# A change to a kernel

A Trainium2 kernel in Tile for eight cores. Each change is traced through the code before it is run; then its result is given, and at the end why.

## The inputs

From the reference program:

~~~python
D_MODEL = 1024
BATCH = 1
SEQ = 4096
DEPTH = 1
POOL_WIDTH = 256
POOL_GROUPS = 4
POOL_WINDOWS = (2, 4, 8, 16)
CONV_WIDTH = 256
CONV_KERNEL = 31
HEAD_DIM = 64
N_Q_HEADS = 8
N_KV_HEADS = 2
Q_PER_KV = N_Q_HEADS // N_KV_HEADS
ATTN_WIDTH = N_Q_HEADS * HEAD_DIM
KV_WIDTH = N_KV_HEADS * HEAD_DIM
WINDOW = 128
BLOCK = 128
D_MIX = POOL_WIDTH + CONV_WIDTH + ATTN_WIDTH
D_IN = 2 * POOL_WIDTH + 3 * CONV_WIDTH + 2 * ATTN_WIDTH + 2 * KV_WIDTH
EPS = 1e-6
kernel_name = "hybrid_pool_conv_swa_block"
_drawn_inputs = setup_float32
def setup_float32(seed: int = 0) -> dict:
    key = jax.random.key(0)
    ks = jax.random.split(key, 14)
    f32 = jnp.float32
    gw = POOL_WIDTH // POOL_GROUPS
    x = jax.random.normal(ks[0], (BATCH, SEQ, D_MODEL), f32)
    ln_g = 1.0 + 0.05 * jax.random.normal(ks[1], (DEPTH, D_MODEL), f32)
    w_in = jax.random.normal(ks[2], (DEPTH, D_MODEL, D_IN), f32) * D_MODEL ** -0.5
    pool_w = jax.random.normal(ks[3], (DEPTH, POOL_GROUPS, gw, gw), f32) * gw ** -0.5
    pool_scale = 0.5 + 0.05 * jax.random.normal(ks[4], (DEPTH, POOL_WIDTH), f32)
    conv_dw = jax.random.normal(ks[5], (DEPTH, CONV_KERNEL, CONV_WIDTH), f32) * CONV_KERNEL ** -0.5
    conv_b = 0.02 * jax.random.normal(ks[6], (DEPTH, CONV_WIDTH), f32)
    conv_ln_g = 1.0 + 0.05 * jax.random.normal(ks[7], (DEPTH, CONV_WIDTH), f32)
    conv_ln_b = 0.02 * jax.random.normal(ks[8], (DEPTH, CONV_WIDTH), f32)
    conv_pw = jax.random.normal(ks[9], (DEPTH, CONV_WIDTH, CONV_WIDTH), f32) * CONV_WIDTH ** -0.5
    attn_sinks = 0.5 * jax.random.normal(ks[10], (DEPTH, N_Q_HEADS), f32)
    w_out = jax.random.normal(ks[11], (DEPTH, D_MIX, D_MODEL), f32) * D_MIX ** -0.5
    final_g = 1.0 + 0.05 * jax.random.normal(ks[12], (D_MODEL,), f32)
    return {"x": x, "ln_g": ln_g, "w_in": w_in, "pool_w": pool_w, "pool_scale": pool_scale,
            "conv_dw": conv_dw, "conv_b": conv_b, "conv_ln_g": conv_ln_g, "conv_ln_b": conv_ln_b,
            "conv_pw": conv_pw, "attn_sinks": attn_sinks, "w_out": w_out, "final_g": final_g}
def setup_float32(seed=0):
    import zlib
    import numpy as np
    out = dict(_drawn_inputs(seed))
    spreads = {}
    factors = {'ln_g': 2.748,
     'pool_scale': 4.61,
     'conv_b': 8.0,
     'conv_ln_g': 5.353,
     'conv_ln_b': 31.468,
     'attn_sinks': 18.457}
    for name, (base, spread) in spreads.items():
        noise = np.random.default_rng([zlib.crc32(name.encode()), seed]).standard_normal(out[name].shape)
        drawn = base * np.exp(spread * noise) if base else spread * noise
        out[name] = __import__('jax').numpy.asarray(drawn.astype(out[name].dtype))
    for name, factor in factors.items():
        out[name] = (out[name] * factor).astype(out[name].dtype)
    return out
def setup_inputs():
    return {k: jnp.asarray(v).astype(jnp.bfloat16) for k, v in setup_float32(0).items()}
~~~

## The kernel

This version passes the check below.

~~~python
from collections import deque
from contextlib import ExitStack
import ml_dtypes
import numpy as np
import concourse.bass as bass
from concourse import mybir
from concourse.libnrt import (
    PhysicalAddress,
    get_dma_mask_from_physical,
    logical_to_physical_core_id,
)
BF = mybir.dt.bfloat16
F32 = mybir.dt.float32
U8 = mybir.dt.uint8
ACT = mybir.ActivationFunctionType
ALU = mybir.AluOpType
AX = mybir.AxisListType
P = 128
D = 1024
KT = D // P
TOK = 512
NT = TOK // P
HALO = 128
HC = 30
HP = 16
EPS = 1e-6
NCORES = 8
POOL_WINDOWS = (2, 4, 8, 16)
GROUPS = ((0, 3), (3, 4))
def input_shard_spec():
    return {}
def _slope(h):
    return 2.0 ** (-8.0 * (h + 1) / 8)
def _consts():
    i = np.arange(P)[:, None]
    j = np.arange(P)[None, :]
    ident = np.eye(P, dtype=np.float32)
    pat32 = (np.arange(P)[:, None] % 32 == np.arange(32)[None, :]).astype(np.float32)
    mcur_t = (i <= j).astype(np.float32)
    augl = np.zeros((P, P), np.float32)
    auglm = np.zeros((P, P), np.float32)
    augr = np.zeros((P, 2, 2 * P), np.float32)
    s = np.arange(2 * P)
    for g in range(2):
        for jh in range(2):
            r = 32 * (2 * g + jh)
            augl[r] = -np.arange(P)
            augl[r + 1] = 1.0
            auglm[r + 2] = 1.0
            for jl in range(2):
                sl = _slope(2 * (2 * jh + jl) + g)
                augr[r, jl] = sl
                augr[r + 1, jl] = sl * (s - P)
                augr[r + 2, jl] = np.where(s < P, -1e30, 0.0)
    tap = np.zeros((P, 12), np.float32)
    t = np.arange(32)[:, None]
    tap[:32, 0:4] = ((t % 4) == np.arange(4)[None, :]) & (t < 31)
    tap[:32, 4:12] = (t // 4) == np.arange(8)[None, :]
    cb = np.concatenate(
        [mcur_t, augl, auglm, augr.reshape(P, 4 * P), pat32, tap], axis=1
    ).astype(ml_dtypes.bfloat16)
    mk = (j <= i).astype(np.uint8)
    fl = np.zeros((NCORES, P, 4 + 32), np.float32)
    for c in range(NCORES):
        fl[c, :, 0] = 0.0 if c == 0 else 1.0
        fl[c, :, 1] = 1.0 if c == 0 else 0.0
        for t in range(2):
            for h in range(2):
                w = POOL_WINDOWS[2 * t + h]
                fl[c, 64 * h:64 * h + 64, 2 + t] = 1.0 / w
                tt = np.arange(16)
                corr = w / np.minimum(tt + 1.0, w) if c == 0 else np.ones(16)
                fl[c, 64 * h:64 * h + 64, 4 + 16 * t:20 + 16 * t] = corr
    return ident.astype(ml_dtypes.bfloat16), cb, mk, fl
def kernel(tc, ins, outs):
    nc = tc.nc
    out = outs[0]
    id_np, cb_np, mk_np, fl_np = _consts()
    id_d = nc.inline_tensor(id_np, name="c_id")
    cb_d = nc.inline_tensor(cb_np, name="c_bf16")
    mk_d = nc.inline_tensor(mk_np, name="c_mask")
    fl_d = nc.inline_tensor(fl_np, name="c_flags")
    x = ins["x"][0]
    w_in = ins["w_in"][0].rearrange("(k p) c -> p k c", p=P)
    w_out = ins["w_out"][0].rearrange("(k p) c -> p k c", p=P)
    pid = nc.sync.partition_id()
    es = ExitStack()
    cst = es.enter_context(tc.sbuf_pool(name="cst", bufs=1))
    wk = es.enter_context(tc.sbuf_pool(name="wk", bufs=2))
    ee = ExitStack()
    ep = ee.enter_context(tc.sbuf_pool(name="early", bufs=1))
    ps = es.enter_context(tc.psum_pool(name="ps", bufs=1))
    dr = es.enter_context(tc.tile_pool(name="dr", bufs=1, space=bass.MemoryType.DRAM))
    def mm(shape, dtype=F32):
        return ps.tile(shape, dtype, tag="mm", name="mm", bufs=3)
    mse = ExitStack()
    mse.enter_context(
        tc.manual_schedule(engines={mybir.EngineType.PE, mybir.EngineType.Pool, mybir.EngineType.SP})
    )
    warm = cst.tile([P, 1], F32, name="warm")
    nc.gpsimd.memset(warm[:], 0.0)
    nc.scalar.activation(warm[:], warm[:], ACT.Tanh)
    mhalf = cst.tile([P, 4], F32, name="mhalf")
    mwarm = cst.tile([P, 1], F32, name="mwarm")
    nc.gpsimd.memset(mhalf[:], -0.5)
    nc.gpsimd.memset(mwarm[:], 1.0)
    nc.gpsimd.tensor_tensor(mwarm[:], mwarm[:], mhalf[:, 0:1], ALU.pow)
    ident_t = cst.tile([P, P], BF, name="ident")
    nc.scalar.dma_start(out=ident_t[:], in_=id_d[:, :])
    ident = ident_t[:]
    lgr = cst.tile([KT, P], BF, name="lgr")
    nc.scalar.dma_start(out=lgr[:], in_=ins["ln_g"][0].rearrange("(k p) -> k p", p=P))
    prow = cst.tile([8, P], BF, name="prow")
    for i, nm_ in enumerate(("pool_scale", "conv_b", "conv_ln_g", "conv_ln_b")):
        nc.scalar.dma_start(
            out=prow[2 * i:2 * i + 2, :], in_=ins[nm_][0].rearrange("(k p) -> k p", p=P)
        )
    xt = [cst.tile([P, D], BF, name=f"x{t}") for t in range(NT + 1)]
    main0 = pid * TOK
    hrow = (pid * TOK + (4096 - HALO)) % 4096
    flg = cst.tile([P, 36], F32, name="flg")
    def loadx(t):
        r0 = hrow if t == 0 else main0 + (t - 1) * P
        nc.sync.dma_start(out=xt[t][:], in_=x[bass.ds(r0, P), :])
    W = {}
    def loadw(name, c0, n, parts=1):
        t = ep.tile([P, KT, n], BF, name=f"w_{name}")
        m = n // parts
        for i in range(parts):
            nc.sync.dma_start(
                out=t[:, :, i * m:i * m + m], in_=w_in[:, :, c0 + i * m:c0 + i * m + m]
            )
        W[name] = t
    for t in (1, 2, 3):
        loadx(t)
    loadw("q", 1280, 512, 2)
    loadx(0)
    nc.sync.dma_start(out=flg[:], in_=fl_d[bass.ds(pid, 1), :, :].rearrange("o p f -> (o p) f"))
    loadw("kv", 1792, 256)
    loadw("cb", 768, 256)
    loadx(4)
    loadw("ca", 512, 256)
    loadw("ga", 2048, 512, 2)
    loadw("up", 0, 256)
    loadw("gc", 1024, 256)
    loadw("gp", 256, 256)
    wo = cst.tile([P, KT, D], BF, name="wo")
    for hf in range(2):
        nc.sync.dma_start(
            out=wo[:, :, hf * 512:hf * 512 + 512], in_=w_out[:, :, hf * 512:hf * 512 + 512]
        )
    cb = cst.tile([P, cb_np.shape[1]], BF, name="cb")
    nc.gpsimd.dma_start(out=cb[:], in_=cb_d[:, :])
    mcurT = cb[:, 0:P]
    augl = cb[:, P:2 * P]
    auglm = cb[:, 2 * P:3 * P]
    augr = cb[:, 3 * P:7 * P].rearrange("p (j s) -> p j s", j=2)
    pat32 = cb[:, 7 * P:7 * P + 32]
    tap = cb[0:32, 7 * P + 32:7 * P + 44]
    mk = cst.tile([P, P], U8, name="mk")
    nc.gpsimd.dma_start(out=mk[:], in_=mk_d[:, :])
    snk = cst.tile([P, 8], BF, name="snk")
    nc.gpsimd.dma_start(out=snk[:], in_=ins["attn_sinks"][0:1, :].to_broadcast([P, 8]))
    TH = 544
    h_all = ep.tile([P, 2, TH], BF, name="h_all")
    for _, t1 in GROUPS:
        c = HC + t1 * P
        nc.gpsimd.memset(h_all[:, :, c:c + 1], 0.0)
    dwr = cst.tile([32, 256], BF, name="dwr")
    nc.gpsimd.memset(dwr[:], 0.0)
    plw = ep.tile([P, 2, P], BF, name="plw")
    nc.gpsimd.memset(plw[:], 0.0)
    pwt = cst.tile([P, 2, 256], BF, name="pwt")
    fg = cst.tile([P, D], BF, name="fg")
    def late_loads():
        nc.gpsimd.dma_start(out=dwr[0:31, :], in_=ins["conv_dw"][0])
        nc.gpsimd.dma_start(out=pwt[:], in_=ins["conv_pw"][0].rearrange("(k p) c -> p k c", p=P))
        for h in range(2):
            nc.gpsimd.dma_start(
                out=plw[64 * h:64 * h + 64, :, 64 * h:64 * h + 64],
                in_=ins["pool_w"][0].rearrange("(t h) c d -> h c t d", h=2)[h],
            )
        nc.gpsimd.dma_start(
            out=fg[:], in_=ins["final_g"].rearrange("(o d) -> o d", o=1).to_broadcast([P, D])
        )
    def rsqrt(dst, src):
        n = dst.shape[-1]
        v = wk.tile([P, n], F32, name="rsv", bufs=4)
        nc.gpsimd.tensor_scalar(v[:], src, EPS, None, ALU.add)
        nc.gpsimd.tensor_tensor(dst, v[:], mhalf[:, 0:n], ALU.pow)
    par = cst.tile([P, 40], F32, name="par")
    lngf = par[:, 0:8]
    lg_ps = ps.tile([P, 8], BF, tag="pt", name="pt")
    nc.tensor.transpose(lg_ps[:], lgr[:], ident[0:KT, 0:KT])
    nc.vector.tensor_copy(lngf, lg_ps[:])
    ssq = cst.tile([P, 8], F32, name="ssq")
    rst = cst.tile([P, 8], F32, name="rst")
    xT = ep.tile([P, KT, TOK + HALO], BF, name="xT")
    def norm_a(t):
        junk = wk.tile([P, D], BF, name="junk", bufs=1)
        nc.scalar.activation(
            junk[:], xt[t][:], ACT.Square, scale=1.0 / 32, accum_out=ssq[:, t:t + 1]
        )
        rsqrt(rst[:, t:t + 1], ssq[:, t:t + 1])
        if t == 0:
            nc.gpsimd.tensor_tensor(rst[:, 0:1], rst[:, 0:1], flg[:, 0:1], ALU.mult)
        xn = wk.tile([P, D], BF, name="xn")
        nc.vector.tensor_scalar(xn[:], xt[t][:], rst[:, t:t + 1], None, ALU.mult)
        return xn
    def norm_b(t, xn):
        tp = mm([P, KT, P], BF)
        for k in range(KT):
            nc.tensor.transpose(tp[:, k, :], xn[:, k * P:(k + 1) * P], ident)
        nc.vector.tensor_tensor(
            xT[:, :, t * P:(t + 1) * P],
            tp[:],
            lngf.rearrange("p (k o) -> p k o", o=1).to_broadcast([P, KT, P]),
            ALU.mult,
        )
    pscf = par[:, 16:18]
    cvbf = par[:, 10:12]
    clgf = par[:, 12:14]
    clbf = par[:, 14:16]
    clgh = par[:, 20:22]
    clbh = par[:, 22:24]
    nsnk = par[:, 24:32]
    augl0 = cst.tile([P, P], BF, name="augl0")
    def params():
        pr_ps = ps.tile([P, 8], BF, tag="pt", name="pt")
        nc.tensor.transpose(pr_ps[:], prow[:], ident[0:8, 0:8])
        nc.vector.tensor_copy(par[:, 8:16], pr_ps[:])
        nc.vector.tensor_scalar(par[:, 16:24], par[:, 8:16], 0.5, None, ALU.mult)
        nc.vector.tensor_scalar(
            nsnk.rearrange("p (g j) -> p g j", g=2), snk[:].rearrange("p (j g) -> p g j", g=2),
            -1.0, None, ALU.mult,
        )
        nc.vector.scalar_tensor_tensor(augl0[:], auglm, flg[:, 1:2], augl, ALU.mult, ALU.add)
    lw = ep.tile([32, 8, 4, 32], BF, name="lw")
    dmat = ep.tile([P, 64, 32], BF, name="dmat")
    dsb = ep.tile([P, 8, 8], F32, name="dsb")
    def build_taps1():
        nc.gpsimd.tensor_tensor(
            lw[:],
            dwr[:].rearrange("s (g o c) -> s g o c", g=8, o=1).to_broadcast([32, 8, 4, 32]),
            tap[:, 0:4].rearrange("s (a j b) -> s a j b", a=1, b=1).to_broadcast([32, 8, 4, 32]),
            ALU.mult,
        )
    def build_taps2():
        dps = mm([P, 8, 8])
        for g in range(8):
            nc.tensor.matmul(
                dps[:, g, :], lw[:, g].rearrange("s j c -> s (j c)"), tap[:, 4:12],
                start=True, stop=True,
            )
        nc.scalar.mul(dsb[:], dps[:], 0.5)
        nc.gpsimd.tensor_tensor(
            dmat[:],
            dsb[:].rearrange("p g (m o) -> p (g m) o", o=1).to_broadcast([P, 64, 32]),
            pat32.rearrange("p (o c) -> p o c", o=1).to_broadcast([P, 64, 32]),
            ALU.mult,
        )
    def proj(o, name, c, sl):
        for k in range(KT):
            nc.tensor.matmul(
                o, W[name][:, k, c * P:(c + 1) * P], xT[:, k, sl],
                start=(k == 0), stop=(k == KT - 1),
            )
    bg = deque()
    def tick():
        if bg:
            bg.popleft()()
    def flush():
        while bg:
            tick()
    def proj_many(name, cs, sl, evac):
        n = sl.stop - sl.start
        per = max(1, 512 // n)
        for i in range(0, len(cs), per):
            part = cs[i:i + per]
            tick()
            o = mm([P, len(part), n])
            for a, c in enumerate(part):
                proj(o[:, a, :], name, c, sl)
            evac(o, part[0], len(part))
    def tsl(g, halo=0):
        t0, t1 = GROUPS[g]
        return slice(HALO + t0 * P - (halo if g == 0 else 0), HALO + t1 * P)
    hdr = dr.tile([256, TH], BF, name="hdr")
    hr = []
    def conv_in(g):
        t0, t1 = GROUPS[g]
        sl = tsl(g, HC)
        n = sl.stop - sl.start
        o0 = sl.start - (HALO - HC)
        ni = (t1 - t0) * P + 28
        h = ep.tile([P, 8, ni], BF, name=f"hr{g}")
        hr.append(h)
        per = min(2, max(1, 512 // n))
        for c0 in range(0, 2, per):
            tick()
            b_ps = mm([P, per, n])
            for a in range(per):
                proj(b_ps[:, a, :], "cb", c0 + a, sl)
            tb = wk.tile([P, 512], F32, name="th")
            tbv = tb[:, 0:per * n].rearrange("p (m n) -> p m n", m=per)
            nc.scalar.activation(tbv, b_ps[:], ACT.Tanh, scale=0.5)
            tick()
            a_ps = mm([P, per, n])
            for a in range(per):
                proj(a_ps[:, a, :], "ca", c0 + a, sl)
            nc.vector.scalar_tensor_tensor(
                h_all[:, c0:c0 + per, o0:o0 + n], tbv, 1.0, a_ps[:], ALU.add, ALU.mult
            )
        r0 = t0 * P
        w0 = 0 if g == 0 else o0
        w1 = r0 + ni + 3
        for ct in range(2):
            nc.sync.dma_start(out=hdr[ct * P:(ct + 1) * P, w0:w1], in_=h_all[:, ct, w0:w1])
        for ct in range(2):
            for jt in range(4):
                nc.sync.dma_start(
                    out=h[32 * jt:32 * jt + 32, 4 * ct:4 * ct + 4, :],
                    in_=hdr[ct * P:(ct + 1) * P, r0 + jt:r0 + jt + ni].rearrange(
                        "(g c) i -> c g i", c=32
                    ),
                )
    kT = cst.tile([P, TOK + HALO], BF, name="kT")
    kS = cst.tile([P, TOK + HALO], BF, name="kS")
    vt = cst.tile([P, NT + 1, P], BF, name="vt")
    vd = cst.tile([P, NT, P], BF, name="vd")
    qT = cst.tile([P, 4, TOK], BF, name="qT")
    def kv_in(g):
        t0, t1 = GROUPS[g]
        sl = tsl(g, HALO)
        n = sl.stop - sl.start
        k_ps = mm([P, n])
        proj(k_ps[:], "kv", 0, sl)
        nc.vector.tensor_copy(kT[:, sl], k_ps[:])
        nc.scalar.copy(kS[64:128, sl], k_ps[0:64, :])
        nc.scalar.copy(kS[0:64, sl], k_ps[64:128, :])
        a, b = sl.start // P, sl.stop // P
        v_ps = mm([P, b - a, P])
        for t in range(a, b):
            for k in range(KT):
                nc.tensor.matmul(
                    v_ps[:, t - a, :], xT[:, k, t * P:(t + 1) * P], W["kv"][:, k, P:2 * P],
                    start=(k == 0), stop=(k == KT - 1),
                )
        nc.scalar.mul(vt[:, a:b, :], v_ps[:], 0.5)
        nc.vector.tensor_tensor(
            vd[:, t0:t1, :], vt[:, t0 + 1:t1 + 1, :], vt[:, t0:t1, :], ALU.subtract
        )
    def q_in(g, cs):
        t0, t1 = GROUPS[g]
        def ev(o, c, m):
            nc.scalar.mul(qT[:, c:c + m, t0 * P:t1 * P], o[:], 0.125)
        proj_many("q", cs, tsl(g), ev)
    yT = cst.tile([P, KT, TOK], BF, name="yT")
    sga = cst.tile([P, 4, TOK], BF, name="sga")
    sgc = cst.tile([P, 2, TOK], BF, name="sgc")
    sgp = cst.tile([P, 2, TOK], BF, name="sgp")
    def gate(name, dst, g, cs):
        t0, t1 = GROUPS[g]
        def ev(o, c, m):
            n = (t1 - t0) * P
            th = wk.tile([P, 512], F32, name="th")
            tv = th[:, 0:m * n].rearrange("p (m n) -> p m n", m=m)
            nc.scalar.activation(tv, o[:], ACT.Tanh, scale=0.5)
            nc.vector.scalar_tensor_tensor(
                dst[:, c:c + m, t0 * P:t1 * P], tv, 1.0, o[:], ALU.add, ALU.mult
            )
        proj_many(name, cs, tsl(g), ev)
    PN = {}
    def attn_scores(b):
        sp = [ps.tile([P, 4, 2 * P], F32, tag=f"S{g}", name=f"S{g}") for g in range(2)]
        al = augl0[:] if b == 0 else augl
        for jl in range(2):
            for jh in range(2):
                j = 2 * jh + jl
                for g in range(2):
                    nc.tensor.matmul(
                        sp[g][:, j, :],
                        qT[64 * g:64 * g + 64, j, b * P:(b + 1) * P],
                        (kT if jh == g else kS)[64 * g:64 * g + 64, b * P:(b + 2) * P],
                        start=True, stop=False,
                    )
            for jh in range(2):
                j = 2 * jh + jl
                for g in range(2):
                    r = 32 * (2 * g + jh)
                    nc.tensor.matmul(
                        sp[g][:, j, :], al[r:r + 32, :], augr[r:r + 32, jl, :],
                        start=False, stop=True, tile_position=(r, 0),
                    )
        mx = wk.tile([P, 8], F32, name="mx")
        nm = wk.tile([P, 8], F32, name="nm")
        es_ = wk.tile([P, 8], F32, name="es")
        pr = wk.tile([P, 8, P], BF, name="pr")
        sm = wk.tile([P, 8], F32, name="sm")
        def part1(g):
            m = sp[g][:, :, 0:P]
            h0 = 4 * g
            nc.vector.copy_predicated(
                m, mk[:].rearrange("p (o j) -> p o j", o=1).to_broadcast([P, 4, P]),
                sp[g][:, :, P:2 * P],
            )
            nc.vector.tensor_reduce(mx[:, h0:h0 + 4], m, AX.X, ALU.max)
            nc.vector.scalar_tensor_tensor(
                nm[:, h0:h0 + 4], mx[:, h0:h0 + 4], -1.0, nsnk[:, h0:h0 + 4], ALU.mult, ALU.min
            )
        def part2(g):
            h0 = 4 * g
            for h in range(4):
                nc.scalar.activation(
                    pr[:, h0 + h, :], sp[g][:, h, 0:P], ACT.Exp,
                    bias=nm[:, h0 + h:h0 + h + 1], accum_out=sm[:, h0 + h:h0 + h + 1],
                )
        def step1():
            part1(0)
            part1(1)
            part2(0)
        def fin():
            nc.vector.tensor_tensor(es_[:], nm[:], nsnk, ALU.subtract)
            nc.scalar.activation(es_[:], es_[:], ACT.Exp)
            nc.vector.tensor_tensor(sm[:], sm[:], es_[:], ALU.add)
            nc.vector.reciprocal(sm[:], sm[:])
            pn = wk.tile([P, 8, P], BF, name="pn")
            for h in range(8):
                nc.vector.tensor_scalar(pn[:, h, :], pr[:, h, :], sm[:, h:h + 1], None, ALU.mult)
            PN[b] = pn
        bg.extend((step1, lambda: part2(1), fin))
    PT = {}
    def attn_tr(b):
        pn = PN.pop(b)
        pt_ps = ps.tile([P, 8, P], BF, tag="pt", name="pt")
        for h in range(8):
            nc.tensor.transpose(pt_ps[:, h, :], pn[:, h, :], ident)
        pt = wk.tile([P, 8, P], BF, name="pt")
        nc.scalar.copy(pt[:], pt_ps[:])
        pc = wk.tile([P, 8, P], BF, name="pc")
        nc.vector.tensor_tensor(
            pc[:], pt[:], mcurT.rearrange("p (o j) -> p o j", o=1).to_broadcast([P, 8, P]), ALU.mult
        )
        PT[b] = (pt, pc)
    def attn_pv(b):
        pt, pc = PT.pop(b)
        pv = mm([P, 4, P])
        for kv in range(2):
            for i, (src, v) in enumerate(((pt, vt), (pc, vd))):
                for g in range(2):
                    nc.tensor.matmul(
                        pv[64 * g:64 * g + 64, 2 * kv:2 * kv + 2, :],
                        v[:, b, 64 * kv:64 * kv + 64],
                        src[:, 4 * g + 2 * kv:4 * g + 2 * kv + 2, :],
                        start=(i == 0), stop=(i == 1),
                    )
        bs = slice(b * P, (b + 1) * P)
        nc.vector.tensor_tensor(yT[:, 4:8, bs], pv[:], sga[:, :, bs], ALU.mult)
    u_all = ep.tile([P, 2, HP + TOK], F32, name="u_all")
    dif = cst.tile([P, 2, TOK], BF, name="dif")
    NM = max(b - a for a, b in GROUPS) * P
    def pool_in(g):
        t0, t1 = GROUPS[g]
        sl = tsl(g, HP)
        o0 = sl.start - (HALO - HP)
        def ev(o, c, m):
            nc.scalar.copy(u_all[:, c:c + m, o0:o0 + sl.stop - sl.start], o[:])
        proj_many("up", [0, 1], sl, ev)
        n = (t1 - t0) * P
        L = HP + n
        u = u_all[:, :, t0 * P:t0 * P + L]
        s2 = ep.tile([P, 2, HP + NM], F32, name="s2")
        s4 = ep.tile([P, HP + NM], F32, name="s4")
        s8 = ep.tile([P, HP + NM], F32, name="s8")
        F = ep.tile([P, 2, NM], F32, name="poolF")
        add = lambda o, a, b: nc.gpsimd.tensor_tensor(o, a, b, ALU.add)
        lo, hi = slice(0, 64), slice(64, 128)
        m0 = HP
        for ct in range(2):
            add(s2[:, ct, 1:L], u[:, ct, 1:L], u[:, ct, 0:L - 1])
        nc.gpsimd.tensor_copy(F[lo, 0, 0:n], s2[lo, 0, m0:L])
        add(F[hi, 0, 0:n], s2[hi, 0, m0:L], s2[hi, 0, m0 - 2:L - 2])
        add(s4[:, 3:L], s2[:, 1, 3:L], s2[:, 1, 1:L - 2])
        add(s8[:, 7:L], s4[:, 7:L], s4[:, 3:L - 4])
        nc.gpsimd.tensor_copy(F[lo, 1, 0:n], s8[lo, m0:L])
        add(F[hi, 1, 0:n], s8[hi, m0:L], s8[hi, m0 - 8:L - 8])
        if g == 0:
            nc.gpsimd.tensor_tensor(
                F[:, :, 0:16], F[:, :, 0:16], flg[:, 4:36].rearrange("p (t i) -> p t i", t=2), ALU.mult
            )
        def diff():
          for ct in range(2):
            nc.vector.scalar_tensor_tensor(
                dif[:, ct, t0 * P:t1 * P], F[:, ct, 0:n], flg[:, 2 + ct:3 + ct], u[:, ct, HP:L],
                ALU.mult, ALU.subtract,
            )
        DIFF[g] = diff
    DIFF = {}
    def pool_out(g):
        t0, t1 = GROUPS[g]
        sl = slice(t0 * P, t1 * P)
        for ct in range(2):
            p_ps = mm([P, (t1 - t0) * P])
            nc.tensor.matmul(p_ps[:], plw[:, ct, :], dif[:, ct, sl], start=True, stop=True)
            nc.vector.scalar_tensor_tensor(
                yT[:, ct, sl], p_ps[:], pscf[:, ct:ct + 1], sgp[:, ct, sl], ALU.mult, ALU.mult
            )
    cvo = cst.tile([P, 2, TOK], BF, name="cvo")
    hn = cst.tile([P, NT, 256], BF, name="hn")
    hs = cst.tile([P, 2, TOK], BF, name="hs")
    def conv_taps(g):
        t0, t1 = GROUPS[g]
        n = (t1 - t0) * P
        for ct in range(2):
            c_ps = mm([P, n])
            for m in range(8):
                for gq in range(4):
                    q = 4 * ct + gq
                    nc.tensor.matmul(
                        c_ps[32 * gq:32 * gq + 32, :],
                        dmat[:, 8 * q + m, :],
                        hr[g][:, q, 4 * m:4 * m + n],
                        start=(m == 0), stop=(m == 7),
                        tile_position=(0, 32 * gq),
                    )
            nc.scalar.activation(
                cvo[:, ct, t0 * P:t1 * P], c_ps[:], ACT.Identity, bias=cvbf[:, ct:ct + 1]
            )
    def conv_norm1(g):
        t0, t1 = GROUPS[g]
        m = t1 - t0
        ct_ps = mm([P, m, 256], BF)
        for t in range(m):
            for ct in range(2):
                nc.tensor.transpose(
                    ct_ps[:, t, ct * P:(ct + 1) * P], cvo[:, ct, (t0 + t) * P:(t0 + t + 1) * P], ident
                )
        st = wk.tile([P, m, 6], F32, name=f"st{g}", bufs=1)
        mv = wk.tile([P, m, 2], F32, name=f"mv{g}", bufs=1)
        rs = wk.tile([P, m], F32, name=f"rs{g}", bufs=1)
        for t in range(m):
            nc.vector.bn_stats(st[:, t, :], ct_ps[:, t, :])
            nc.vector.bn_aggr(mv[:, t, :], st[:, t, :])
        rsqrt(rs[:], mv[:, :, 1])
        for t in range(m):
            nc.vector.tensor_scalar(
                hn[:, t0 + t, :], ct_ps[:, t, :], mv[:, t, 0:1], rs[:, t:t + 1],
                ALU.subtract, ALU.mult,
            )
    def conv_norm2(g):
        t0, t1 = GROUPS[g]
        m = t1 - t0
        n = m * P
        n_ps = mm([P, 2, n], BF)
        for ct in range(2):
            for t in range(m):
                nc.tensor.transpose(
                    n_ps[:, ct, t * P:(t + 1) * P], hn[:, t0 + t, ct * P:(ct + 1) * P], ident
                )
        for ct in range(2):
            th = wk.tile([P, 512], F32, name="th")
            z = wk.tile([P, 512], F32, name="z", bufs=1)
            nc.scalar.activation(
                th[:, 0:n], n_ps[:, ct, :], ACT.Tanh,
                bias=clbh[:, ct:ct + 1], scale=clgh[:, ct:ct + 1],
            )
            nc.vector.tensor_scalar(
                z[:, 0:n], n_ps[:, ct, :], clgf[:, ct:ct + 1], clbf[:, ct:ct + 1], ALU.mult, ALU.add
            )
            nc.vector.scalar_tensor_tensor(
                hs[:, ct, t0 * P:t1 * P], th[:, 0:n], 1.0, z[:, 0:n], ALU.add, ALU.mult
            )
    def conv_out(g):
        t0, t1 = GROUPS[g]
        sl = slice(t0 * P, t1 * P)
        for dt in range(2):
            o_ps = mm([P, (t1 - t0) * P])
            for ct in range(2):
                nc.tensor.matmul(
                    o_ps[:], pwt[:, ct, dt * P:(dt + 1) * P], hs[:, ct, sl],
                    start=(ct == 0), stop=(ct == 1),
                )
            nc.vector.scalar_tensor_tensor(
                yT[:, 2 + dt, sl], o_ps[:], 0.25, sgc[:, dt, sl], ALU.mult, ALU.mult
            )
    ot = [cst.tile([P, D], BF, name=f"ot{t}") for t in range(NT)]
    KORD = [4, 5, 6, 7, 0, 1, 2, 3]
    def out_proj(t):
        xo = wk.tile([P, D], F32, name="xo")
        fss = wk.tile([P, 2], F32, name="fss")
        frs = wk.tile([P, 1], F32, name="frs")
        for hf in range(2):
            o_ps = mm([P, 512])
            hsl = slice(hf * 512, hf * 512 + 512)
            for i, k in enumerate(KORD):
                nc.tensor.matmul(
                    o_ps[:], yT[:, k, t * P:(t + 1) * P], wo[:, k, hsl],
                    start=(i == 0), stop=(i == KT - 1),
                )
            nc.vector.tensor_tensor(xo[:, hsl], o_ps[:], xt[t + 1][:, hsl], ALU.add)
            junk = wk.tile([P, D], BF, name="junk", bufs=1)
            nc.scalar.activation(
                junk[:, 0:512], xo[:, hsl], ACT.Square, scale=1.0 / 32, accum_out=fss[:, hf:hf + 1]
            )
        nc.gpsimd.tensor_tensor(fss[:, 0:1], fss[:, 0:1], fss[:, 1:2], ALU.add)
        rsqrt(frs[:], fss[:, 0:1])
        nc.vector.scalar_tensor_tensor(ot[t][:], xo[:], frs[:], fg[:], ALU.mult, ALU.mult)
    recv = []
    pid0 = pid == 0
    def send(cc, w, rest=False):
        for arm in tc.SwitchCoreId([mybir.EngineType.Pool], n=128):
            rank = arm.logical % NCORES
            base = arm.logical - rank
            masks = {}
            for r in range(1, NCORES):
                src = logical_to_physical_core_id(base + r, arm.node_id_4, trn_type="TRN2")
                dst = logical_to_physical_core_id(base, arm.node_id_4, trn_type="TRN2")
                masks[r] = get_dma_mask_from_physical(src, dst)
            if rank == 0:
                if w == 0:
                    cc.wait_entry_barrier(synchronizes=[r[:] for r in recv])
                inc = sum(bin(m).count("1") for m in masks.values())
                cc.wait_inc(cc.sems[w], inc, acquire=[recv[w][:]])
            else:
                pa = PhysicalAddress.from_phys(dst, node_id=arm.node_id_4)
                cc.remote_dma(
                    recv[w][:, rank - 1, :], ot[w][:],
                    remote_sem=cc.sems[w], pid=pa.pnc, routing_id=pa.rid,
                    dma_engine_mask=masks[rank],
                )
        nc.sync.dma_start(out=out[0][w * P:(w + 1) * P, :], in_=ot[w][:], cond=pid0)
        nc.sync.dma_start(
            out=out[0].rearrange("(r t) d -> t r d", r=NCORES)[w * P:(w + 1) * P, 1:NCORES, :],
            in_=recv[w][:],
            cond=pid0,
        )
    A, B = 0, 1
    x1 = norm_a(1)
    x2 = norm_a(2)
    norm_b(1, x1)
    x3 = norm_a(3)
    norm_b(2, x2)
    norm_b(3, x3)
    x0 = norm_a(0)
    q_in(A, [0])
    norm_b(0, x0)
    x4 = norm_a(4)
    q_in(A, [1])
    norm_b(4, x4)
    late_loads()
    build_taps1()
    q_in(A, [2, 3])
    params()
    kv_in(A)
    attn_scores(0)
    conv_in(A)
    build_taps2()
    flush()
    attn_scores(1)
    gate("ga", sga, A, [0])
    attn_tr(0)
    gate("ga", sga, A, [1, 2])
    flush()
    attn_scores(2)
    gate("ga", sga, A, [3])
    attn_tr(1)
    attn_pv(0)
    pool_in(A)
    flush()
    attn_pv(1)
    gate("gc", sgc, A, [0])
    attn_tr(2)
    gate("gc", sgc, A, [1])
    attn_pv(2)
    gate("gp", sgp, A, [0, 1])
    conv_taps(A)
    conv_in(B)
    conv_norm1(A)
    kv_in(B)
    q_in(B, [0, 1, 2, 3])
    attn_scores(3)
    gate("ga", sga, B, [0, 1, 2, 3])
    DIFF[A]()
    conv_norm2(A)
    tick()
    pool_in(B)
    pool_out(A)
    gate("gc", sgc, B, [0, 1])
    conv_out(A)
    flush()
    gate("gp", sgp, B, [0, 1])
    conv_taps(B)
    out_proj(0)
    attn_tr(3)
    conv_norm1(B)
    DIFF[B]()
    pool_out(B)
    attn_pv(3)
    ee.close()
    rp = es.enter_context(tc.sbuf_pool(name="rp", bufs=1, reuse_waits="tile"))
    recv.extend(rp.tile([P, NCORES - 1, D], BF, name=f"recv{w}") for w in range(NT))
    with tc.collective(
        replica_groups=[list(range(NCORES))], shared_outs=[r[:] for r in recv], sems=NT
    ) as cc:
        send(cc, 0)
        out_proj(1)
        conv_norm2(B)
        send(cc, 1)
        out_proj(2)
        conv_out(B)
        send(cc, 2)
        out_proj(3)
        send(cc, 3)
    mse.close()
    es.close()
~~~

## The check

Each version is built for the chip and then run in the instruction-level simulator with its race detector on. The run must end, and the outputs must be finite and agree with the reference within bounds. A version can fail by a data race, a semaphore race, a deadlock, NaN or inf, wrong values, a read of memory that it has not written, or a refusal by the build. The simulator fills memory that was never written with NaN and refuses most reads of bytes that still belong to an earlier tile. Tile gives a tile its slot at its first write; tiles of one tag take their slots in the order in which the code first writes them, while other ready work may be reordered; a deadlock over slots is found when the kernel is built. The race detector takes semaphore waits and drains, with what follows from them, as order. Queue order serves between TensorE's matmuls and transposes, except in the row-tile case below; on another engine it does not order a compute instruction's write after an earlier compute instruction's read, whatever the distance. It also counts as data races, when nothing orders them, two engines on one PSUM bank and 32-partition quadrant, reads included; two matmuls from different row tiles of one tiling mode into one bank and quadrant; and two Pool instructions in which different Q7 cores both read or both write the same 16 partitions, the cores being counted from each operand's start partition. A wait on an engine's compute instruction covers its earlier compute instructions. Most reads of SBUF or PSUM bytes last written under another tensor's name are refused, padding included.

## Change 1, to the kernel above

~~~diff
--- before.py
+++ after.py
@@ -95,7 +95,7 @@
         return ps.tile(shape, dtype, tag="mm", name="mm", bufs=3)
     mse = ExitStack()
     mse.enter_context(
-        tc.manual_schedule(engines={mybir.EngineType.PE, mybir.EngineType.Pool, mybir.EngineType.SP})
+        tc.manual_schedule()
     )
     warm = cst.tile([P, 1], F32, name="warm")
     nc.gpsimd.memset(warm[:], 0.0)
@@ -204,7 +204,7 @@
         rsqrt(rst[:, t:t + 1], ssq[:, t:t + 1])
         if t == 0:
             nc.gpsimd.tensor_tensor(rst[:, 0:1], rst[:, 0:1], flg[:, 0:1], ALU.mult)
-        xn = wk.tile([P, D], BF, name="xn")
+        xn = wk.tile([P, D], BF, name="xn", tag="pr")
         nc.vector.tensor_scalar(xn[:], xt[t][:], rst[:, t:t + 1], None, ALU.mult)
         return xn
     def norm_b(t, xn):
@@ -235,12 +235,13 @@
             -1.0, None, ALU.mult,
         )
         nc.vector.scalar_tensor_tensor(augl0[:], auglm, flg[:, 1:2], augl, ALU.mult, ALU.add)
-    lw = ep.tile([32, 8, 4, 32], BF, name="lw")
+    lw_t = wk.tile([P, D], F32, name="lw", tag="xo", bufs=3)
+    lw = lw_t[0:32, 0:512].bitcast(BF).rearrange("s (g j c) -> s g j c", g=8, j=4)
     dmat = ep.tile([P, 64, 32], BF, name="dmat")
     dsb = ep.tile([P, 8, 8], F32, name="dsb")
     def build_taps1():
         nc.gpsimd.tensor_tensor(
-            lw[:],
+            lw,
             dwr[:].rearrange("s (g o c) -> s g o c", g=8, o=1).to_broadcast([32, 8, 4, 32]),
             tap[:, 0:4].rearrange("s (a j b) -> s a j b", a=1, b=1).to_broadcast([32, 8, 4, 32]),
             ALU.mult,
@@ -395,7 +396,7 @@
         mx = wk.tile([P, 8], F32, name="mx")
         nm = wk.tile([P, 8], F32, name="nm")
         es_ = wk.tile([P, 8], F32, name="es")
-        pr = wk.tile([P, 8, P], BF, name="pr")
+        pr = wk.tile([P, 8, P], BF, name="pr", tag="pr")
         sm = wk.tile([P, 8], F32, name="sm")
         def part1(g):
             m = sp[g][:, :, 0:P]
@@ -424,7 +425,7 @@
             nc.scalar.activation(es_[:], es_[:], ACT.Exp)
             nc.vector.tensor_tensor(sm[:], sm[:], es_[:], ALU.add)
             nc.vector.reciprocal(sm[:], sm[:])
-            pn = wk.tile([P, 8, P], BF, name="pn")
+            pn = wk.tile([P, 8, P], BF, name="pn", bufs=1)
             for h in range(8):
                 nc.vector.tensor_scalar(pn[:, h, :], pr[:, h, :], sm[:, h:h + 1], None, ALU.mult)
             PN[b] = pn
@@ -469,10 +470,12 @@
         n = (t1 - t0) * P
         L = HP + n
         u = u_all[:, :, t0 * P:t0 * P + L]
-        s2 = ep.tile([P, 2, HP + NM], F32, name="s2")
-        s4 = ep.tile([P, HP + NM], F32, name="s4")
-        s8 = ep.tile([P, HP + NM], F32, name="s8")
-        F = ep.tile([P, 2, NM], F32, name="poolF")
+        big = lambda nm_: wk.tile([P, D], F32, name=nm_, tag="xo", bufs=3)
+        s2 = big("s2")[:, 0:2 * (HP + NM)].rearrange("p (t l) -> p t l", t=2)
+        s48 = big("s48")
+        s4 = s48[:, 0:HP + NM]
+        s8 = s48[:, 512:512 + HP + NM]
+        F = big("poolF")[:, 0:2 * NM].rearrange("p (t l) -> p t l", t=2)
         add = lambda o, a, b: nc.gpsimd.tensor_tensor(o, a, b, ALU.add)
         lo, hi = slice(0, 64), slice(64, 128)
         m0 = HP
@@ -586,7 +589,7 @@
     ot = [cst.tile([P, D], BF, name=f"ot{t}") for t in range(NT)]
     KORD = [4, 5, 6, 7, 0, 1, 2, 3]
     def out_proj(t):
-        xo = wk.tile([P, D], F32, name="xo")
+        xo = wk.tile([P, D], F32, name="xo", tag="xo", bufs=3)
         fss = wk.tile([P, 2], F32, name="fss")
         frs = wk.tile([P, 1], F32, name="frs")
         for hf in range(2):
@@ -605,9 +608,10 @@
         nc.gpsimd.tensor_tensor(fss[:, 0:1], fss[:, 0:1], fss[:, 1:2], ALU.add)
         rsqrt(frs[:], fss[:, 0:1])
         nc.vector.scalar_tensor_tensor(ot[t][:], xo[:], frs[:], fg[:], ALU.mult, ALU.mult)
-    recv = []
+    recv = [cst.tile([P, NCORES - 1, D], BF, name=f"recv{w}") for w in range(2)]
     pid0 = pid == 0
-    def send(cc, w, rest=False):
+    def send(cc, w):
+        i = w % 2
         for arm in tc.SwitchCoreId([mybir.EngineType.Pool], n=128):
             rank = arm.logical % NCORES
             base = arm.logical - rank
@@ -617,15 +621,15 @@
                 dst = logical_to_physical_core_id(base, arm.node_id_4, trn_type="TRN2")
                 masks[r] = get_dma_mask_from_physical(src, dst)
             if rank == 0:
-                if w == 0:
-                    cc.wait_entry_barrier(synchronizes=[r[:] for r in recv])
+                if i == 0:
+                    cc.wait_entry_barrier(synchronizes=[r[:] for r in recv[w:w + 2]])
                 inc = sum(bin(m).count("1") for m in masks.values())
-                cc.wait_inc(cc.sems[w], inc, acquire=[recv[w][:]])
+                cc.wait_inc(cc.sems[i], inc, acquire=[recv[w][:]])
             else:
                 pa = PhysicalAddress.from_phys(dst, node_id=arm.node_id_4)
                 cc.remote_dma(
                     recv[w][:, rank - 1, :], ot[w][:],
-                    remote_sem=cc.sems[w], pid=pa.pnc, routing_id=pa.rid,
+                    remote_sem=cc.sems[i], pid=pa.pnc, routing_id=pa.rid,
                     dma_engine_mask=masks[rank],
                 )
         nc.sync.dma_start(out=out[0][w * P:(w + 1) * P, :], in_=ot[w][:], cond=pid0)
@@ -633,6 +637,10 @@
             out=out[0].rearrange("(r t) d -> t r d", r=NCORES)[w * P:(w + 1) * P, 1:NCORES, :],
             in_=recv[w][:],
             cond=pid0,
+        )
+    def waves(w):
+        return tc.collective(
+            replica_groups=[list(range(NCORES))], shared_outs=[r[:] for r in recv[w:w + 2]], sems=2
         )
     A, B = 0, 1
     x1 = norm_a(1)
@@ -651,6 +659,10 @@
     build_taps1()
     q_in(A, [2, 3])
     params()
+    mse.close()
+    mse.enter_context(
+        tc.manual_schedule(engines={mybir.EngineType.PE, mybir.EngineType.Pool, mybir.EngineType.SP})
+    )
     kv_in(A)
     attn_scores(0)
     conv_in(A)
@@ -665,49 +677,49 @@
     gate("ga", sga, A, [3])
     attn_tr(1)
     attn_pv(0)
+    conv_taps(A)
+    flush()
     pool_in(A)
-    flush()
+    conv_norm1(A)
     attn_pv(1)
     gate("gc", sgc, A, [0])
     attn_tr(2)
+    conv_norm2(A)
     gate("gc", sgc, A, [1])
     attn_pv(2)
-    gate("gp", sgp, A, [0, 1])
-    conv_taps(A)
+    gate("gp", sgp, A, [0])
+    conv_out(A)
+    gate("gp", sgp, A, [1])
+    DIFF[A]()
     conv_in(B)
-    conv_norm1(A)
+    pool_out(A)
     kv_in(B)
     q_in(B, [0, 1, 2, 3])
     attn_scores(3)
+    tick()
+    out_proj(0)
+    flush()
+    pool_in(B)
+    conv_taps(B)
     gate("ga", sga, B, [0, 1, 2, 3])
-    DIFF[A]()
-    conv_norm2(A)
-    tick()
-    pool_in(B)
-    pool_out(A)
-    gate("gc", sgc, B, [0, 1])
-    conv_out(A)
-    flush()
-    gate("gp", sgp, B, [0, 1])
-    conv_taps(B)
-    out_proj(0)
-    attn_tr(3)
     conv_norm1(B)
-    DIFF[B]()
-    pool_out(B)
-    attn_pv(3)
+    with waves(0) as cc:
+        send(cc, 0)
+        out_proj(1)
+        attn_tr(3)
+        gate("gc", sgc, B, [0, 1])
+        conv_norm2(B)
+        DIFF[B]()
+        gate("gp", sgp, B, [0, 1])
+        attn_pv(3)
+        pool_out(B)
+        conv_out(B)
+        send(cc, 1)
     ee.close()
     rp = es.enter_context(tc.sbuf_pool(name="rp", bufs=1, reuse_waits="tile"))
-    recv.extend(rp.tile([P, NCORES - 1, D], BF, name=f"recv{w}") for w in range(NT))
-    with tc.collective(
-        replica_groups=[list(range(NCORES))], shared_outs=[r[:] for r in recv], sems=NT
-    ) as cc:
-        send(cc, 0)
-        out_proj(1)
-        conv_norm2(B)
-        send(cc, 1)
-        out_proj(2)
-        conv_out(B)
+    recv.extend(rp.tile([P, NCORES - 1, D], BF, name=f"recv{w}") for w in (2, 3))
+    out_proj(2)
+    with waves(2) as cc:
         send(cc, 2)
         out_proj(3)
         send(cc, 3)
~~~

### Trace

1. The hunks, in order.
 - `tc.manual_schedule()` loses its engine list, so every engine is scheduled manually. After `params()` the context is closed and the three-engine form entered again.
 - `xn` and `pr` share tag "pr" in `wk` (2 slots).
 - `lw` becomes a bitcast view of an F32 tile, tag "xo", 3 slots.
 - `pn` goes to one slot.
 - `s2`, `s4`, `s8`, `F` become views of three "xo" tiles. `xo` gets 3 slots.
 - `recv` 0 and 1 move to `cst`; 2 and 3 stay in `rp`.
 - `send` uses `i = w % 2` for semaphores and barrier; `waves(w)` opens one of two collectives, two semaphores each.
 - The call order is rewritten from `attn_pv(0)` on.

2. The manual first section. With ACT and DVE also in code order, a cycle needs an instruction that waits for a later one. `norm_a(1)`, `norm_a(2)`, `norm_b(1)`, `norm_a(3)`, `norm_b(2)`, `norm_b(3)`, `norm_a(0)`, `norm_b(0)`, `norm_a(4)`, `norm_b(4)`: at most two `xn` are live, and the third first write follows the transposes of the first. Each `mm` tile is evacuated in the code right after its matmuls. `ExitStack.close()` leaves the stack reusable, so the second `enter_context` and the final `mse.close()` are legal Python. No backward wait appears.

3. Tag "pr". Both shapes are 2048 bytes per partition. First writes: x1, x2, x3, x0, x4, then pr(0) to pr(3). pr(0) takes x0's slot, already read by `norm_b(0)`; pr(1) takes x4's. pr(2) needs `fin` of block 0, run by the ticks of `conv_in(A)`, before `attn_scores(1)`. All of `pr` is written by eight activations before `fin` reads it.

4. One slot for `pn`. Could `fin` of block b precede `attn_tr(b-1)`?
 - Block 0: `conv_in(A)` has n = 414, so per = 1 and four ticks; all three parts run.
 - Block 1: `gate("ga", sga, A, [0])` ticks `step1`; `attn_tr(0)` comes next; `[1, 2]` ticks `part2` and `fin`.
 - Block 2: gate `[3]` ticks `step1`; `attn_tr(1)`; then the `flush()` after `conv_taps(A)` runs `fin`.
 - Block 3: `tick()`, `out_proj(0)`, `flush()`, long after `attn_tr(2)`.
 Each `fin` follows the transposes of the previous `pn`. The S0/S1 tiles also drain before the next `attn_scores`.

5. Tag "xo", slots 0, 1, 2 in turn: lw 0, s2(A) 1, s48(A) 2, F(A) 0, xo(0) 1, s2(B) 2, s48(B) 0, F(B) 1, xo(1) 2, xo(2) 0, xo(3) 1.
 - F(A) needs the matmuls of `build_taps2`, which precede `pool_in(A)`.
 - s48(B) needs `DIFF[A]()`, called before `conv_in(B)`, while `pool_in(B)` comes later.
 - F(B) needs the last read of xo(0), the `ot[0]` instruction. It waits for `frs`, whose Pool instructions precede `pool_in(B)` on the manually ordered Pool queue.
 - xo(3) needs `DIFF[B]()`, inside the first collective and before `out_proj(3)`.
 A free-list choice in place of rotation needs the same releases or fewer. No slot cycle.

6. Shapes and written bytes. `lw_t[0:32, 0:512]` is 1024 bf16, equal to 8·4·32; only partitions 0..31 are written and read. s2 takes 2·400 = 800 of 1024 columns; s4 is 0..399; s8 is 512..911; F takes 768. Column 0 of s2 is unwritten: its reads start at 1 for `s2[:, 1, 1:L - 2]` and at 14 for `m0 - 2`. s4 is written from 3 and read from 3; s8 is written from 7 and read from 8. F is written over 0:n in both halves and planes before `diff` reads it. No stale byte is read.

7. Pool cores. `F[hi, ...]` starts at partition 64, so other cores serve those partitions than in full-height instructions. The Trainium skill's GPSIMD page says consecutive Pool instructions do not synchronise the cores. Does s2(B) overwrite s48(A) while `add(F[hi, 1, ...], s8[hi ...])` still reads? They are different tiles of one tag, so the new first write carries the slot release, which depends on every accessor of the old tile; Tile turns this into waits. s4 and s8 occupy disjoint columns, so putting them in one tile adds no overlap of bytes.

8. Order of data in the new schedule.
 - `conv_taps(A)` needs `dmat` and `hr[0]`, both produced before `attn_scores(1)`.
 - `conv_norm1(A)`, `conv_norm2(A)`, `conv_out(A)` follow in order, and both `sgc` columns for A exist before `conv_out(A)`.
 - `pool_out(A)` follows gate `gp` columns 0 and 1 and `DIFF[A]()`.
 - `out_proj(0)` reads yT columns 0:128: k = 0,1 from `pool_out(A)`, 2,3 from `conv_out(A)`, 4..7 from `attn_pv(0)`. All precede it.
 - `out_proj(1)` and `out_proj(2)` use group A and `attn_pv(1)`, `attn_pv(2)`.
 - For B, gates `ga`, `gc`, `gp` precede `attn_pv(3)`, `conv_out(B)`, `pool_out(B)`; `conv_norm2(B)` precedes `conv_out(B)`. All precede `out_proj(3)`.
 Nothing is read before its writer appears.

9. PSUM. S0 and S1 take two banks each, `mm` three, `pt` one: eight, unchanged. `conv_norm1(A)` holds its `mm` tile until `rsqrt` runs on Pool behind `pool_in(A)`; those Pool instructions wait only for ACT copies of earlier projections and for lw's release. No loop with PE arises.

10. SBUF space, bytes per partition, tiles padded to 32.
 - cst without recv: small constants, idents and rows 864; x 10240; flg 160; wo 16384; cb 1888; mk and snk 160; dwr, pwt, fg 3584; par, ssq, rst, augl0 480; kT, kS, vt, vd 4864; qT 4096; yT 8192; gates 8192; dif, cvo, hn, hs 8192; ot 8192. Sum 75488. Two recv of 14336 make 104160.
 - wk: rsv 128, junk 2048, pr 4096, th 4096, four small pairs 256, pn 2048, pt 4096, pc 4096, statistics 256, z 2048, xo 12288, fss and frs 128. Sum 35584.
 - ep: weights 40960, u_all 4224, h_all 2176, plw 512, xT 10240, dmat 4096, dsb 256, hr0 6592, hr1 2496. Sum 71552.
 Total 211296. The SBUF page of the Trainium skill gives about 208 KiB, so about 1,500 remain. Would `tb` with `name="th"` be a separate tag? The weights all come from variable `t` in a one-slot pool and stay live together, so the given name decides. It fits, narrowly. Later `rp` needs 28672 in the space that ep leaves.

11. The collectives. `waves(0)` slices `recv[0:2]`, the two `cst` tiles; `recv.extend` comes before `waves(2)`, so `recv[2:4]` exists. `i == 0` holds for w = 0 and 2, so each collective has its barrier on rank 0, covering its own two tiles. Wave w increments and waits on `cc.sems[i]` of its own context with the same `inc`. Could a peer's wave 2 write land while ep is still read on core 0? The `shared_outs` of `waves(2)` names the two rp tiles, whose reuse waits cover the ep accessors of their bytes. Could wave 2 increments meet the wait of wave 0? Rank 0 passes both first waits on Pool before it reaches the second barrier. How the contexts assign physical semaphores and hold peers is not printed; nothing printed shows a crossing.

12. Pool waiting inside the first collective. Rank 0 blocks in `wait_inc` until seven peers send `ot[0]`; peers produce it without anything from rank 0 but the barrier, which is met first. `out_proj(1)` and the later Pool work come after. No cross-core cycle.

13. No certain fault was found. The riskiest items are the SBUF total, closed by 211296 against about 212,800, and two collectives in sequence, closed by `if i == 0` with `recv[w:w + 2]`. The riskiest new access is F(A) in a shared slot until `DIFF[A]()`, which precedes `pool_in(B)`. The forecast is a pass; what remains is a space refusal or the unseen handling of the second collective's semaphores.

Verdict before the run: it passes the check (chance of passing: 74 in 100).

### Result

The version failed with a semaphore race.

~~~text
concourse.bass_interp.WorkerRaceCondition: Worker process crashed during simulation: 1 (exit code 1), 2 (exit code 1), 3 (exit code 1), 4 (exit code 1), 5 (exit code 1), 6 (exit code 1), 7 (exit code 1), 8 (exit code 1)
Worker 1 raised bass_rust.SemaphoreRace: core 3 (I-1706) increments semaphore 255:monotonic_255 from 16 to 18 and is ordered neither after Pool (I-1271)'s wait for it >= 16 nor after core 0 (I-1264) (incremented it to 2), core 4 (I-1264) (incremented it to 4), core 2 (I-1264) (incremented it to 6), core 7 (I-1264) (incremented it to 8), core 3 (I-1264) (incremented it to 10), core 1 (I-1264) (incremented it to 12), core 5 (I-1264) (incremented it to 14), core 6 (I-1264) (incremented it to 16), which that wait counted: on hardware it may land first and be what that wait saw instead.
(The other workers' errors are in this exception's `raised`, and on stderr.)
~~~

## Trying a fix

The message: core 3's increment I-1706 takes semaphore 255 from 16 to 18, unordered against Pool I-1271's wait for 16 and the eight I-1264 increments of 2 it counted. These are likely the entry signals of `waves(2)` and `waves(0)`, and I-1271 the first barrier wait. Data flows only towards rank 0, and `wait_inc` is declarative, so no acknowledgement holds a peer's second signal back. The added `with waves(2) as cc:` set this off. A repair needs either an acknowledgement or one entry barrier. One barrier needs all four `recv` tiles early: the q, kv, cb, ca, ga and up weights are dead after gate `ga` of B and hold 32768 bytes, against 28672 for `recv` 2 and 3. Their own pool can close there.

~~~diff
--- before.py
+++ after.py
@@ -89,5 +89,6 @@
     wk = es.enter_context(tc.sbuf_pool(name="wk", bufs=2))
     ee = ExitStack()
-    ep = ee.enter_context(tc.sbuf_pool(name="early", bufs=1))
+    ep = es.enter_context(tc.sbuf_pool(name="early", bufs=1))
+    wp = ee.enter_context(tc.sbuf_pool(name="wts", bufs=1))
     ps = es.enter_context(tc.psum_pool(name="ps", bufs=1))
     dr = es.enter_context(tc.tile_pool(name="dr", bufs=1, space=bass.MemoryType.DRAM))
@@ -125,5 +126,5 @@
     W = {}
     def loadw(name, c0, n, parts=1):
-        t = ep.tile([P, KT, n], BF, name=f"w_{name}")
+        t = (ep if name in ("gc", "gp") else wp).tile([P, KT, n], BF, name=f"w_{name}")
         m = n // parts
         for i in range(parts):
@@ -612,5 +613,4 @@
     pid0 = pid == 0
     def send(cc, w):
-        i = w % 2
         for arm in tc.SwitchCoreId([mybir.EngineType.Pool], n=128):
             rank = arm.logical % NCORES
@@ -622,13 +622,13 @@
                 masks[r] = get_dma_mask_from_physical(src, dst)
             if rank == 0:
-                if i == 0:
-                    cc.wait_entry_barrier(synchronizes=[r[:] for r in recv[w:w + 2]])
+                if w == 0:
+                    cc.wait_entry_barrier(synchronizes=[r[:] for r in recv])
                 inc = sum(bin(m).count("1") for m in masks.values())
-                cc.wait_inc(cc.sems[i], inc, acquire=[recv[w][:]])
+                cc.wait_inc(cc.sems[w], inc, acquire=[recv[w][:]])
             else:
                 pa = PhysicalAddress.from_phys(dst, node_id=arm.node_id_4)
                 cc.remote_dma(
                     recv[w][:, rank - 1, :], ot[w][:],
-                    remote_sem=cc.sems[i], pid=pa.pnc, routing_id=pa.rid,
+                    remote_sem=cc.sems[w], pid=pa.pnc, routing_id=pa.rid,
                     dma_engine_mask=masks[rank],
                 )
@@ -639,7 +639,7 @@
             cond=pid0,
         )
-    def waves(w):
+    def waves():
         return tc.collective(
-            replica_groups=[list(range(NCORES))], shared_outs=[r[:] for r in recv[w:w + 2]], sems=2
+            replica_groups=[list(range(NCORES))], shared_outs=[r[:] for r in recv], sems=NT
         )
     A, B = 0, 1
@@ -704,5 +704,8 @@
     gate("ga", sga, B, [0, 1, 2, 3])
     conv_norm1(B)
-    with waves(0) as cc:
+    ee.close()
+    rp = es.enter_context(tc.sbuf_pool(name="rp", bufs=1, reuse_waits="tile"))
+    recv.extend(rp.tile([P, NCORES - 1, D], BF, name=f"recv{w}") for w in (2, 3))
+    with waves() as cc:
         send(cc, 0)
         out_proj(1)
@@ -716,9 +719,5 @@
         conv_out(B)
         send(cc, 1)
-    ee.close()
-    rp = es.enter_context(tc.sbuf_pool(name="rp", bufs=1, reuse_waits="tile"))
-    recv.extend(rp.tile([P, NCORES - 1, D], BF, name=f"recv{w}") for w in (2, 3))
-    out_proj(2)
-    with waves(2) as cc:
+        out_proj(2)
         send(cc, 2)
         out_proj(3)
~~~

With one collective, as in the passing kernel, no second entry signal can reach semaphore 255, and each wave has its own semaphore. The peak stays at the trace's 211296 bytes; the late pool needs 28672 of the 32768 freed. All six released weights have their last matmul before `ee.close()`; gc and gp stay. The remaining risks are the pool nesting with `early` kept open and a fault in the last two waves that the race hid. Chance of passing: 84 in 100.

The patched version passed the check.

The run confirms that one collective with one entry barrier clears the race and that the freed weight space holds `recv` 2 and 3; the patched version was not run on a chip. It cures the fault. "A repair needs either an acknowledgement or one entry barrier" is too narrow: the rule binds increments of one semaphore. Given up are the second collective and a first entry signal independent of the weights' space.

## Why change 1 failed

The rule: an increment must be ordered after the wait it could disturb, or after the increments which that wait counted. Core 0 sends no wave, yet it is among the eight cores whose I-1264 the wait counted, so semaphore 255 carries entry signals. Core 3's I-1706 is its entry signal for `waves(2)`, and it is ordered after neither. Before the change the single `with tc.collective(...)` protected these lines, because no core had a second entry signal to send.

On a chip no harm is shown by the printed code or the message; only the checker objects.

The trace in hindsight. Step 11 went wrong. It asked "Could wave 2 increments meet the wait of wave 0?" and answered that "Rank 0 passes both first waits on Pool before it reaches the second barrier." That orders rank 0's own instructions only. The question was what orders a peer's second signal after another core's first wait, or after the signals which that wait counted. Step 11 looked at `cc.sems[i]` and left the barrier's own count untested.

The blocking in step 12 is also false, though its conclusion of no cross-core cycle stands: `cc.wait_inc` executes nothing by default, so rank 0 does not block there on Pool. The later read of `recv[w]`, the `nc.sync.dma_start` with `in_=recv[w][:]`, waits for the count.

Step 5 lists the "xo" slots in the order of the `big(...)` calls, but a slot is given at the first write. `pool_in` writes `F` with `tensor_copy(F[lo, 0, 0:n], ...)` before it writes `s4`. With slots taken in turn, as step 5 assumes, they would be lw 0, s2(A) 1, F(A) 2, s48(A) 0, xo(0) 1, s2(B) 2, F(B) 0, s48(B) 1, xo(1) 2, xo(2) 0, xo(3) 1. In that order it would be s48(A) that needs the matmuls of `build_taps2`, s2(B) that needs `DIFF[A]()`, s48(B) that needs the last read of xo(0), and xo(2) that needs `DIFF[B]()`. Each of these comes earlier in the code, so the conclusion of no slot cycle stands, in the patched version too. In that order step 7's pair of s2(B) over s48(A) would likewise be F(B) over s48(A), with the same answer. Step 13's closing line, `if i == 0`, shows that each collective has a barrier, not that the two barriers are apart.

To carry over. When one collective is split into two, check for each semaphore they may share, the entry barrier's included, what orders every peer's second increment after each core's first wait, or after the increments which that wait counted; one core's program order does not supply it.
